# Feed-forward norm: reciprocal root of the row sums deferred into the first up-projection, with the scratch tags reassigned to suit

A Trainium2 kernel in Tile, reviewed for correctness before it was run.

## The reference

~~~python
import math
import jax, jax.numpy as jnp
from jax import lax
import numpy as np
D_MODEL = 2048
BATCH = 1
SEQ = 256
DEPTH = 1
DEC_BATCH = 8
DEC_SEQ = 8
PAST_LEN = 1024
PAGE_SIZE = 128
D_CONV = D_MODEL // 2
CONV_WIDTH = 3
HEAD_DIM = 64
N_HEADS = (D_MODEL // 2) // HEAD_DIM
N_KV_HEADS = N_HEADS // 4
GROUP = N_HEADS // N_KV_HEADS
D_ATTN = N_HEADS * HEAD_DIM
D_KV = N_KV_HEADS * HEAD_DIM
WINDOW = 128
NUM_BUCKETS = 32
MAX_DISTANCE = 128
D_FF = -(-8 * D_MODEL // (3 * 256)) * 256
EPS = 1e-6
SPLIT_SIZES = (D_CONV, D_CONV, D_CONV, D_ATTN, D_KV, D_KV, D_MODEL, D_MODEL)
D_IN_PROJ = 3 * D_CONV + D_ATTN + 2 * D_KV + 2 * D_MODEL
kernel_name = 'hybrid_shortconv_swa_sink_decoder_step'
def rms_norm(x, g):
    xf = x.astype(jnp.float32)
    y = xf * lax.rsqrt(jnp.mean(xf * xf, axis=-1, keepdims=True) + EPS)
    return (y * g.astype(jnp.float32)).astype(x.dtype)
def t5_bucket(dist):
    dist = jnp.maximum(dist, 0)
    max_exact = NUM_BUCKETS // 2
    ratio = jnp.log(jnp.maximum(dist, 1).astype(jnp.float32) / max_exact) / math.log(MAX_DISTANCE / max_exact)
    large = max_exact + (ratio * (NUM_BUCKETS - max_exact)).astype(jnp.int32)
    large = jnp.minimum(large, NUM_BUCKETS - 1)
    return jnp.where(dist < max_exact, dist, large)
def window_attend(q, k, v, dist, valid, rel_bias, sinks):
    s = jnp.einsum('...qhgd,...shd->...hgqs', q, k).astype(jnp.float32) * (HEAD_DIM ** -0.5)
    bias = rel_bias.astype(jnp.float32)[t5_bucket(dist)]
    bias = jnp.moveaxis(bias, -1, 0).reshape(N_KV_HEADS, GROUP, dist.shape[0], dist.shape[1])
    s = jnp.where(valid, s + bias, -jnp.inf)
    sink = sinks.astype(jnp.float32).reshape(N_KV_HEADS, GROUP, 1, 1)
    m = jnp.maximum(jnp.max(s, axis=-1, keepdims=True), sink)
    p = jnp.exp(s - m)
    p = p / (jnp.sum(p, axis=-1, keepdims=True) + jnp.exp(sink - m))
    return jnp.einsum('...hgqs,...shd->...qhgd', p.astype(v.dtype), v)
def prompt_attention(q, k, v, rel_bias, sinks):
    b, t = q.shape[0], q.shape[1]
    nb = t // WINDOW
    qb = q.reshape(b, nb, WINDOW, N_KV_HEADS, GROUP, HEAD_DIM)
    kc = k.reshape(b, nb, WINDOW, N_KV_HEADS, HEAD_DIM)
    vc = v.reshape(b, nb, WINDOW, N_KV_HEADS, HEAD_DIM)
    kb = jnp.concatenate([jnp.concatenate([jnp.zeros_like(kc[:, :1]), kc[:, :-1]], axis=1), kc], axis=2)
    vb = jnp.concatenate([jnp.concatenate([jnp.zeros_like(vc[:, :1]), vc[:, :-1]], axis=1), vc], axis=2)
    qi = jnp.arange(WINDOW)[:, None]
    kj = jnp.arange(2 * WINDOW)[None, :]
    dist = qi + WINDOW - kj
    in_win = (dist >= 0) & (dist < WINDOW)
    key_pos = jnp.arange(nb)[:, None, None] * WINDOW - WINDOW + kj[None]
    valid = (in_win[None] & (key_pos >= 0))[:, None, None]
    o = window_attend(qb, kb, vb, dist, valid, rel_bias, sinks)
    return o.reshape(b, t, D_ATTN)
def sample_attention(q, k, v, k_win, v_win, rel_bias, sinks):
    b, t = q.shape[0], q.shape[1]
    wc = k_win.shape[1]
    kf = jnp.concatenate([k_win.astype(k.dtype), k], axis=1)
    vf = jnp.concatenate([v_win.astype(v.dtype), v], axis=1)
    dist = jnp.arange(t)[:, None] + wc - jnp.arange(wc + t)[None, :]
    valid = (dist >= 0) & (dist < WINDOW)
    o = window_attend(q.reshape(b, t, N_KV_HEADS, GROUP, HEAD_DIM), kf, vf, dist, valid, rel_bias, sinks)
    return o.reshape(b, t, D_ATTN), kf[:, -wc:], vf[:, -wc:]
def short_conv(u, prev, w):
    t = u.shape[1]
    full = jnp.concatenate([prev.astype(u.dtype), u], axis=1)
    out = w[0] * full[:, 0:t]
    for j in range(1, CONV_WIDTH):
        out = out + w[j] * full[:, j:j + t]
    return out, full[:, -(CONV_WIDTH - 1):]
def decoder_layer(x, conv_prev, k_win, v_win, rel_bias, w_in, w_conv, w_conv_out, sinks,
                  w_attn_out, w_o, g_mix, g_ffn, w_gate, w_up, w_down):
    b, t = x.shape[0], x.shape[1]
    xn = rms_norm(x, g_mix)
    z = xn @ w_in
    parts = []
    start = 0
    for size in SPLIT_SIZES:
        parts.append(z[..., start:start + size])
        start += size
    b_gate, c_gate, h_conv, q, k, v, gate_c, gate_a = parts
    u = c_gate * h_conv
    if conv_prev is None:
        conv_prev = jnp.zeros((b, CONV_WIDTH - 1, D_CONV), x.dtype)
    conv_out, conv_state = short_conv(u, conv_prev, w_conv)
    y_conv = (b_gate * conv_out) @ w_conv_out
    k = k.reshape(b, t, N_KV_HEADS, HEAD_DIM)
    v = v.reshape(b, t, N_KV_HEADS, HEAD_DIM)
    if k_win is None:
        attn = prompt_attention(q, k, v, rel_bias, sinks)
        wc = min(WINDOW, t)
        k_state, v_state = k[:, t - wc:], v[:, t - wc:]
    else:
        attn, k_state, v_state = sample_attention(q, k, v, k_win, v_win, rel_bias, sinks)
    y_attn = attn @ w_attn_out
    merged = jax.nn.sigmoid(gate_c) * y_conv + jax.nn.sigmoid(gate_a) * y_attn
    h = x + merged @ w_o
    hn = rms_norm(h, g_ffn)
    h = h + (jax.nn.silu(hn @ w_gate) * (hn @ w_up)) @ w_down
    return h, conv_state, k_state, v_state
def setup_inputs(seed: int = 0) -> dict:
    key = jax.random.key(seed)
    ks = jax.random.split(key, 20)
    f32 = jnp.float32
    wc = min(WINDOW, PAST_LEN)
    def nrm(k, shape, scale):
        return jax.random.normal(k, shape, f32) * scale
    return {
        'x_prompt': nrm(ks[0], (BATCH, SEQ, D_MODEL), 1.0),
        'x_sample': nrm(ks[1], (DEC_BATCH, DEC_SEQ, D_MODEL), 1.0),
        'cache_k': nrm(ks[2], (DEPTH, DEC_BATCH, wc, N_KV_HEADS, HEAD_DIM), 1.0),
        'cache_v': nrm(ks[3], (DEPTH, DEC_BATCH, wc, N_KV_HEADS, HEAD_DIM), 1.0),
        'state_conv': nrm(ks[4], (DEPTH, DEC_BATCH, CONV_WIDTH - 1, D_CONV), 1.0),
        'rel_bias': nrm(ks[5], (NUM_BUCKETS, N_HEADS), 0.5),
        'w_in': nrm(ks[6], (DEPTH, D_MODEL, D_IN_PROJ), D_MODEL ** -0.5),
        'w_conv': nrm(ks[7], (DEPTH, CONV_WIDTH, D_CONV), CONV_WIDTH ** -0.5),
        'w_conv_out': nrm(ks[8], (DEPTH, D_CONV, D_MODEL), D_CONV ** -0.5),
        'sinks': nrm(ks[9], (DEPTH, N_HEADS), 0.5),
        'w_attn_out': nrm(ks[10], (DEPTH, D_ATTN, D_MODEL), D_ATTN ** -0.5),
        'w_o': nrm(ks[11], (DEPTH, D_MODEL, D_MODEL), D_MODEL ** -0.5),
        'g_mix': 1.0 + nrm(ks[12], (DEPTH, D_MODEL), 0.02),
        'g_ffn': 1.0 + nrm(ks[13], (DEPTH, D_MODEL), 0.02),
        'w_gate': nrm(ks[14], (DEPTH, D_MODEL, D_FF), D_MODEL ** -0.5),
        'w_up': nrm(ks[15], (DEPTH, D_MODEL, D_FF), D_MODEL ** -0.5),
        'w_down': nrm(ks[16], (DEPTH, D_FF, D_MODEL), D_FF ** -0.5),
        'g_final': 1.0 + nrm(ks[17], (D_MODEL,), 0.02),
    }
def reference(x_prompt, x_sample, cache_k, cache_v, state_conv, rel_bias, w_in, w_conv, w_conv_out,
              sinks, w_attn_out, w_o, g_mix, g_ffn, w_gate, w_up, w_down, g_final):
    hp, hs = x_prompt, x_sample
    kp_l, vp_l, cp_l, ks_l, vs_l, cs_l = [], [], [], [], [], []
    for l in range(DEPTH):
        lw = (w_in[l], w_conv[l], w_conv_out[l], sinks[l], w_attn_out[l], w_o[l],
              g_mix[l], g_ffn[l], w_gate[l], w_up[l], w_down[l])
        hp, cp, kp, vp = decoder_layer(hp, None, None, None, rel_bias, *lw)
        hs, cs, ksm, vsm = decoder_layer(hs, state_conv[l], cache_k[l], cache_v[l], rel_bias, *lw)
        kp_l.append(kp); vp_l.append(vp); cp_l.append(cp)
        ks_l.append(ksm); vs_l.append(vsm); cs_l.append(cs)
    y_prompt = rms_norm(hp, g_final)
    y_sample = rms_norm(hs, g_final)
    return (y_prompt, y_sample, jnp.stack(kp_l), jnp.stack(vp_l), jnp.stack(cp_l),
            jnp.stack(ks_l), jnp.stack(vs_l), jnp.stack(cs_l))
_drawn_inputs = setup_inputs
def setup_inputs(seed=0):
    import zlib
    import numpy as np
    out = dict(_drawn_inputs(seed))
    spreads = {}
    factors = {'sinks': 8.0, 'g_ffn': 4.149, 'g_final': 2.825}
    for name, (base, spread) in spreads.items():
        noise = np.random.default_rng([zlib.crc32(name.encode()), seed]).standard_normal(out[name].shape)
        drawn = base * np.exp(spread * noise) if base else spread * noise
        out[name] = __import__('jax').numpy.asarray(drawn.astype(out[name].dtype))
    for name, factor in factors.items():
        out[name] = (out[name] * factor).astype(out[name].dtype)
    return out
~~~

## The kernel before

This version passed the check below.

Parts that the change does not touch are left out, as marked.

~~~python
import math
from contextlib import ExitStack
import concourse.bass as bass
import concourse.tile as tile
from concourse import mybir
from concourse._compat import with_exitstack
F32 = mybir.dt.float32
F32R = mybir.dt.float32r
AF = mybir.ActivationFunctionType
ALU = mybir.AluOpType
AX = mybir.AxisListType
PSUM = bass.MemoryType.PSUM
D = 2048
TP, NB, TS = 256, 8, 8
T = TP + NB * TS
DC = 1024
NH, NKV, HD, GRP = 16, 4, 64, 4
DKV = NKV * HD
WIN = 128
NBK = 32
FF = 5632
EPS = 1e-6
NEG = -1.0e30
P = 128
KC = D // P
CW = 256
KT = 4
O_B, O_C, O_H, O_Q = 0, DC, 2 * DC, 3 * DC
O_GC = O_Q + NH * HD
O_GA = O_GC + D
EL = 384
VX = 16 + KC * T
LAG = 3
VW = 16
E0 = D - 512
TR = T - P
NS = 5
JS = T // NS
NP = 8
JT = T // NP
JR = P // NP
JM = 2 * JT - JR
XB = [1] * 4 + [2] * 6
LEAD_X, LEAD_C, LEAD_A, LEAD_M, LEAD_F, LEAD_L = 16, 8, 8, 24, 0, 36
LEAD_W = 4
TOK = [(0, 128), (128, 128), (256, 64)]
@with_exitstack
def hybrid_layer(ctx: ExitStack, tc: tile.TileContext, a: dict, o: list):
# ... lines 49 to 53 left out
    cst = ctx.enter_context(tc.tile_pool(name="cst", bufs=1))
    wp = ctx.enter_context(tc.tile_pool(name="wp", bufs=3))
    wk = ctx.enter_context(tc.tile_pool(name="wk", bufs=2))
    acc = ctx.enter_context(tc.tile_pool(name="acc", bufs=4, space=PSUM))
    aux_p = ExitStack()
    spare_bank = [None, 0]
    aux = [aux_p.enter_context(tc.tile_pool(name="aux", bufs=4, space=PSUM))]
    dr = ctx.enter_context(tc.tile_pool(name="dr", bufs=1, space=bass.MemoryType.DRAM))
    def ps_acc(name):
        if spare_bank[0]:
            spare_bank[1] += 1
            if spare_bank[1] % 5 == 1:
                return spare_bank[0].tile([P, 512], F32, tag="fifth", name=name)
        return acc.tile([P, 512], F32, tag="acc", name=name)
    def ps_aux(name):
        return aux[0].tile([P, 512], F32, tag="aux", name=name)
# ... lines 70 to 78 left out
    UL = TP + 2 + NB * (TS + 2)
    def tmp(tag, name):
        return wk.tile([P, UL], F32, tag=tag, name=u(name))
    def raw_tile():
        return wp.tile([P, KT, CW], F32, tag="wraw", name=u("wraw"), bufs=4)
# ... lines 84 to 95 left out
    def row_tiles(pool, names, n, lead, tiles=None):
        step = n * JS + 16
        tiles = tiles or [pool.tile([P, row_size(n, lead)], F32R, tag=n_, name=n_) for n_ in names]
        return [rows_in(t, lead, step, lambda k: k * JS) for t in tiles]
    def part_tiles():
        hi = wp.tile([P, KT, CW], F32R, tag="whi", name=u("whi"), bufs=3)
        lo = wp.tile([P, KT, CW], F32R, tag="wlo", name=u("wlo"), bufs=3)
# ... lines 103 to 132 left out
    def passes(order, end):
        seq, low = [], []
        for k, c in order:
            if end and low and low[-1][1] != c:
                seq, low = seq + low, []
            seq += [(k, c, 0), (k, c, 1)]
            low.append((k, c, 2))
            if len(low) > LAG:
                seq.append(low.pop(0))
        return seq + low
    def in_turn(order, wide):
# ... lines 144 to 154 left out
    def down_parts():
        tiles = (wp.tile([P, KT * CW + 64], F32R, tag=t, name=u(t), bufs=3) for t in ("whi", "wlo"))
        return [t[:, LEAD_W:LEAD_W + KT * CW].rearrange("p (k n) -> p k n", k=2) for t in tiles]
    def product(load, nk, xh, xl, name, tiles=None, loaded=None):
        ps = [ps_acc(u(name)) for _ in range(2)]
        k0 = 0
        for n in tiles or [min(KT, nk - k) for k in range(0, nk, KT)]:
# ... lines 162 to 167 left out
            for k, c, i in passes(order, k0 + n == nk):
                kc = k0 + k
                w, x = ((hi, xh), (hi, xl), (lo, xh))[i]
                weigh(
                    ps[c][:, :T], w[:, k, c * P:(c + 1) * P], x(kc),
                    start=(kc == 0 and i == 0), stop=(kc == nk - 1 and i == 2),
                )
            k0 += n
# ... lines 176 to 180 left out
    def two_parts(src, tags=("ta", "tb")):
        n = src.shape[-1]
        hi, lo = (wk.tile([P, UL], F32R, tag=t, name=u("part"))[:, :n] for t in tags)
        nc.scalar.activation(hi, src, AF.Copy)
        nc.vector.tensor_sub(lo, src, hi.bitcast(F32))
        return hi, lo
    def over_partitions(out, parts):
        for i, x in enumerate(parts):
            nc.tensor.matmul(out, ones_r, x, start=i == 0, stop=i == 1)
# ... lines 190 to 192 left out
    def blocks_out(dst, src, name="scr"):
        scr = dr.tile(list(src.shape), F32, tag=f"scr{src.shape[1] * src.shape[2]}", name=u(name), bufs=2)
        nc.gpsimd.dma_start(scr, src)
        for b, to in enumerate(dst):
            nc.gpsimd.dma_start(to, scr[:, b].rearrange("(a i) m -> i a m", a=4))
    ident = cst.tile([P, P], F32, name="ident")
    ones = cst.tile([P, 1], F32, name="ones")
    ones_r = cst.tile([P, P], F32R, name="ones_r")
    nc.vector.memset(ones, 1.0)
    nc.vector.tensor_copy(ones_r, ones.to_broadcast([P, P]))
    st_sb = cst.tile([P, 8, 2 * NB], F32, name="st_sb")
    sink_bc = cst.tile([P, NH], F32, name="sink_bc")
    nsink = cst.tile([P, NH], F32, name="nsink")
    sink_s = cst.tile([P, 1], F32, name="sink_s")
    bias_s = cst.tile([P, WIN + TS], F32, name="bias_s")
    blk = cst.tile([64, NB], F32, name="blk")
    rb = cst.tile([P, T], F32, name="rb")
    rbsq = cst.tile([P, T], F32, name="rbsq")
    def rstd_of(ss, shape, name, pool, out=None):
        v = pool.tile(shape, F32, tag=f"rs_v{shape[1]}", name=u(name))
        nc.vector.tensor_scalar(v, ss, 1.0 / D, EPS, op0=ALU.mult, op1=ALU.add)
        return inv_root(v, shape, name, pool, out)
    def inv_root(v, shape, name, pool, out=None):
        s = pool.tile(shape, F32, tag=f"rs_s{shape[1]}", name=u(name))
        r = pool.tile(shape, F32, tag=f"rs_r{shape[1]}", name=u(name))
# ... lines 218 to 224 left out
    xp = ctx.enter_context(tc.tile_pool(name="xp", bufs=1))
    H_STEP = KC // 2 * JM + 16
    H_LOW = NP * H_STEP + LEAD_L
    X1 = H_LOW + KC // 2 * P + 92
    def x_tiles(name):
        return [xp.tile([P, X1], F32R, tag=t, name=f"{name}_{t}") for t in ("xh", "xl")]
    xh, xl = row_tiles(None, (), KC, LEAD_X, x_tiles("x"))
    xv = xp.tile([P, VX + 56], F32, name="xv")
    g_mix, g_ffn, wcv, g_fin = xv[:, 0:VW], xv[:, VX:VX + 16], xv[:, VX + 16:VX + 40], xv[:, VX + 40:]
    hT = xv[:, VW:VX].rearrange("p (k t) -> p k t", k=KC)
    e_scr = dr.tile([NH, EL], F32, name="e_scr")
# ... lines 236 to 238 left out
    zz = zp.enter_context(tc.tile_pool(name="zz", bufs=1, side="right"))
    qs = zz.tile([P, 2, NB, GRP * TS], F32, name="qs")
    kT = zz.tile([P, 2, T], F32, name="kT")
    vT = zz.tile([P, 2, T], F32, name="vT")
    vn = [zz.tile([P, DKV], F32, name=f"vn{t}") for t in range(3)]
    xacc = zz.tile([P, T], F32, name="xacc")
    rel = zz.tile([NBK, NH], F32, name="rel")
    oh = zz.tile([NBK, WIN], F32, name="oh")
    rel_r = zz.tile([NBK, 2, NH], F32R, name="rel_r")
    oh_r = zz.tile([NBK, WIN], F32R, name="oh_r")
    sp = ExitStack()
    st = sp.enter_context(tc.tile_pool(name="st", bufs=1))
    def x_load(i, eng=nc.sync):
        c0, c1 = (VW + sum(XB[:j]) * T if 0 < j < len(XB) else j and VX + 56 for j in (i, i + 1))
        return eng.dma_start(xv[:, c0:c1], a["x_v"][:, c0:c1])
    x_load(0)
    first_w = wp.tile([P, KT // 2, 2 * DKV], F32, tag="wraw", name="first_w", bufs=4)
# ... lines 256 to 258 left out
    first_root = st.tile([P, 1], F32, name="first_root")
# ... lines 260 to 278 left out
    CK = 2 * DKV
    pairs = {0: first_w}
    def load_kv(k0, n):
        if k0 - k0 % 2 not in pairs:
            pairs[k0] = wp.tile([P, KT // 2, CK], F32, tag="wraw", name=u("wraw"), bufs=4)
# ... lines 284 to 289 left out
        hi = wp.tile([P, KT // 2, CK], F32R, tag="whi", name=u("whi"), bufs=3)
        lo = wp.tile([P, KT // 2, CK], F32R, tag="wlo", name=u("wlo"), bufs=3)
# ... lines 292 to 302 left out
    def kv_product(tiles, x_after):
# ... lines 304 to 306 left out
        for i, n in enumerate(tiles):
# ... lines 308 to 315 left out
            if k0 + n == KC:
                order.sort(key=lambda kc: kc[1])
            seq = passes(order, k0 + n == KC)
            if i == 0:
                seq.sort(key=lambda kcm: kcm[2])
            for k, c, m in seq:
                kc = k0 + k
                if k0 and (k, c, m) == (0, 3 if n > 1 else 1, 0) and k0 + n < KC:
                    for kk in range(tiles[i + 1]):
                        x_prep(k0 + n + kk)
                    tick()
                w, x = ((hi, xh), (hi, xl), (lo, xh))[m]
                weigh(
                    ps[c][:, :T], w[:, k, c * P:(c + 1) * P], x(kc),
                    start=(kc == 0 and m == 0), stop=(kc == KC - 1 and m == 2),
                )
            k0 += n
            if i == 0:
                tick()
        return ps
    sk = a["sinks"]
    gate = st.tile([P, 1], F32, name="gate")
    def small_loads():
        behind = nc.gpsimd.tensor_copy(gate, xh(7)[:, 0, 0:1].bitcast(F32))
        with after(behind):
            nc.gpsimd.dma_start(rel, a["rel_bias"])
            nc.gpsimd.dma_start(oh, a["c_onehot"])
            nc.gpsimd.dma_start(sink_bc, sk[0].partition_broadcast(P))
            nc.gpsimd.dma_start(sink_s, bass.AP(sk.tensor, sk.offset, [[1, NH], [0, TS], [1, 1]]))
            nc.gpsimd.dma_start(st_sb, a["state_t"])
            nc.gpsimd.dma_start(blk, a["c_block"])
    def squares(*chunks):
        for k in chunks:
            t = tmp("t" + "abcd"[k % 4], "sq")[:, :T] if k else xacc
            nc.scalar.activation(t, hT[:, k, :], AF.Square)
            if k:
                nc.vector.tensor_add(xacc, xacc, t)
    def start_rest():
        yield
        squares(0)
        yield
        squares(1)
        yield
        squares(2)
        yield
        squares(3)
        for k in range(4, 12, 2):
            yield
            if k == 6:
                small_loads()
            squares(k, k + 1)
    side_work[0] = start_rest()
    ps_kv = kv_product([1] * 4 + [2] * 6, {i: (i + 1,) for i in range(1, 9)})
    for _ in side_work[0]:
        pass
    for c in range(2):
        nc.scalar.activation(kT[:, c, :], ps_kv[c][:, :T], AF.Copy)
    for c in range(2):
        nc.scalar.activation(vT[:, c, :], ps_kv[2 + c][:, :T], AF.Copy)
    sp.close()
    class spare:
        @staticmethod
        def tile(shape, dtype, tag, name):
            return tmp({"v": "tb", "s": "tc", "r": "td"}[tag[3]], name)[:, :shape[1]]
    def first_norm():
        squares(12, 13, 14, 15)
        nc.vector.tensor_scalar(nsink, sink_bc, -1.0, None, op0=ALU.mult)
        e_sb = pr.tile([P, 2, 2 * WIN], F32, tag="w", name="e_sb", bufs=1).rearrange("p g k -> p (g k)")[:NH, :EL]
        nc.vector.memset(e_sb, NEG)
        parts = two_parts(xacc)
        nc.vector.tensor_copy(oh_r, oh)
        nc.scalar.activation(rel_r[:, 0], rel, AF.Copy)
        nc.vector.tensor_sub(rel_r[:, 1], rel, rel_r[:, 0].bitcast(F32))
        yield
        prb, pe_ = ps_aux("prb"), ps_aux("pe_")
        for i in range(2):
            nc.tensor.matmul(pe_[:NH, :WIN], rel_r[:, i], oh_r, start=i == 0, stop=i == 1)
        over_partitions(prb[:, :T], parts)
        rstd_of(prb[:, :T], [P, T], "r1", spare, out=rb)
        for z in (vT, kT):
            for c in range(2):
                nc.vector.tensor_mul(z[:, c, :], z[:, c, :], rb)
        nc.vector.tensor_mul(rbsq, rb, rb)
        nc.vector.tensor_copy(e_sb[:, WIN - 1:2 * WIN - 1], pe_[:NH, :WIN])
        nc.gpsimd.dma_start(e_scr, e_sb)
        nc.gpsimd.dma_start(
            bias_s, bass.AP(e_scr.tensor, e_scr.offset + WIN - TS, [[EL, NH], [1, TS], [1, WIN + TS]])
        )
        for _ in range(3):
            yield
    yp = ExitStack()
    yy = yp.enter_context(tc.tile_pool(name="yy", bufs=1))
    cv_h, cv_l = row_tiles(yy, ("cv_h", "cv_l"), 8, LEAD_C)
    at_row = 2 * NS * JS + JS
    at_t = yy.tile([P, LEAD_A + 8 * at_row + 16], F32R, name="at_t")
    def at_rows(part):
        return [rows_in(at_t, LEAD_A + ch * at_row, 2 * JS + 16, lambda _: part * JS)(0) for ch in range(8)]
    at_h, at_l = (rows.__getitem__ for rows in (at_rows(0), at_rows(1)))
    g18 = yy.tile([P, 8, 2 + 2 * NB], F32, name="g18")
    pr_p = ExitStack()
    pr = pr_p.enter_context(tc.tile_pool(name="pr", bufs=1, side="right"))
    k2 = pr.tile([P, NKV, 2, TP], F32R, name="k2")
    k2h, k2l = k2[:, :, 0], k2[:, :, 1]
    sides = pr.tile([P, 2, WIN], F32, name="sides")
    nc.gpsimd.memset(sides, 1.0)
    nc.gpsimd.affine_select(
        out=sides[:, 0], in_=sides[:, 0], compare_op=ALU.is_ge, fill=0.0, base=-1, pattern=[[-1, WIN]],
        channel_multiplier=1,
    )
    nc.gpsimd.tensor_tensor(sides[:, 1], sides[:, 1], sides[:, 0], op=ALU.subtract)
    def q2(ch, par):
        o = LEAD_A + ch * at_row + par * TP
        return at_t[:, o:o + TP]
    def kv_natural():
        x1, x2 = (
            pr.tile([P, 4, 4 * 32], F32, tag="pT", name=u("x"), bufs=5).rearrange("p a b -> p (a b)")[:, :512].rearrange(
                "p (b m) -> p b m", m=64
            ) for _ in range(2)
        )
        def turned(x, src):
            nc.vector.transpose(
                x.rearrange("p b (j f) -> p j b f", j=2), src.rearrange("p j (b t) -> p j b t", t=32)
            )
        turned(x1, vT[:, :, 0:TP])
        turned(x2[:, 0:6], kT[:, :, P:T])
        turned(x2[:, 6:8], vT[:, :, TP:T])
        yield
        kn = [pr.tile([P, 4, WIN], F32, tag="s", name=u("kn"), bufs=2).rearrange("p g k -> p (g k)") for _ in range(2)]
        rows = [x.rearrange("p (a m) -> p a m", m=64) for x in (*vn, *(x[:, DKV:] for x in kn))]
        part = lambda t, b: rows[t][32 * b:32 * b + 32]
        blocks_out([part(t, b) for t in range(2) for b in range(4)], x1)
        blocks_out([*(part(3, b) for b in range(4)), *(part(t, b) for t in (4, 2) for b in range(2))], x2)
        yield
        yield
# ... lines 450 to 469 left out
    def bias_load(kv, gp):
        bias = pr.tile([P, 2, 2 * WIN], F32, tag="bias", name=u("bias"), bufs=2)
# ... lines 472 to 478 left out
    def prompt_scores(kv, gp, bias):
        j, par = kv // 2, kv % 2
        s = pr.tile([P, 4, WIN], F32, tag="s", name=u("s"), bufs=2)
# ... lines 482 to 492 left out
        w = pr.tile([P, 2, 2 * WIN], F32, tag="w", name=u("w"), bufs=1)
# ... lines 494 to 499 left out
    def prompt_softmax(kv, gp, s):
        h0 = kv * GRP + gp * 2
        mx = wk.tile([P, 2, 2], F32, tag="mx", name=u("mx"))
        den = wk.tile([P, 2, 2], F32, tag="den", name=u("den"))
        es = wk.tile([P, 2, 2], F32, tag="es", name=u("es"))
# ... lines 505 to 517 left out
    def prompt_norm(n, s, den, es):
# ... lines 519 to 522 left out
        x = pr.tile([P, 4 * WIN], F32, tag="x", name=u("x"), bufs=1) if n % 2 else vT.rearrange("p c t -> p (c t)")
# ... lines 524 to 527 left out
        pt = pr.tile([P, 4, 4 * 32], F32, tag="pT", name=u("pT"), bufs=5)
        blocks_out([pt[32 * b:32 * b + 32] for b in range(4)], x)
        return pt
    def prompt_sides(n, pt):
        last2 = pt[:, :, 64:].rearrange("p a (g j) -> p a g j", g=2)
        if n % 4 < 2:
            pm = pr.tile([P, 4, 64], F32, tag="pm", name=u("pm"), bufs=2)
# ... lines 535 to 560 left out
    def prompt_attention():
# ... lines 562 to 564 left out
        for i in range(len(units) + 3):
# ... lines 566 to 575 left out
            yield
            if i >= 4 and i % 4 == 2:
                for n in (i - 5, i - 3):
                    kv, gp = units[n]
# ... lines 580 to 585 left out
    def sample_attention(sm):
        kf = sm.tile([P, NB, 2, W2], F32, name="kf")
        for h in range(0, NB, 2):
            nc.gpsimd.dma_start(kf[:, h:h + 2, :, 0:WIN], a["cache_kt"][:, h:h + 2])
        s = sm.tile([P, NB, W2], F32, name="s_s")
# ... lines 591 to 596 left out
        for base in range(0, NB, 3):
            ps = ps_aux(u("pss"))
            n = min(3, NB - base)
            for b in range(base, base + n):
# ... lines 601 to 615 left out
        def vals(b):
            cv = sm.tile([P, DKV], F32, tag="ckv", name=u("cv"), bufs=8)
# ... lines 618 to 620 left out
        mx = wk.tile([P, NB], F32, tag="smx", name="smx")
        den = wk.tile([P, NB], F32, tag="sden", name="sden")
        es = wk.tile([P, NB], F32, tag="ses", name="ses")
# ... lines 624 to 637 left out
        pn = sm.tile([P, NB, TS], F32, name="pnew")
# ... lines 639 to 642 left out
        pns = sm.tile([64, 4, 32], F32, name="pns")
        ptw = sm.tile([P, NKV, NB * 32], F32, name="ptw")
# ... lines 645 to 655 left out
        ptn = sm.tile([64, NB, P], F32, name="ptn")
# ... lines 657 to 703 left out
    def attention():
        yield from prompt_attention()
        pr_p.close()
        with tc.tile_pool(name="sm", bufs=1, side="right") as sm:
            yield from sample_attention(sm)
    def q_out(j, gp, ps):
        for c in range(2):
            g = gp * 2 + c
            t = tmp("ta", "qt")[:, :TP]
            nc.vector.scalar_tensor_tensor(t, ps[c][:, :TP], HD ** -0.5, rb[:, :TP], op0=ALU.mult, op1=ALU.mult)
            for par in range(2):
# ... lines 715 to 723 left out
    for j in range(2):
        for gp in range(2):
            if (j, gp) == (1, 0):
                once("plain")
            ps = in_pair(O_Q + (j * 2 + gp) * CW, "q")
            pending.append(lambda j=j, gp=gp, ps=ps: q_out(j, gp, ps))
    side_work[0] = attention()
    for cp in range(4):
        c_sb = []
        ps = in_pair(O_C + cp * CW, "C")
        for c in range(2):
            t = tmp("ta", "csb")
            nc.vector.tensor_mul(t[:, :T], ps[c][:, :T], rbsq)
            c_sb.append(t)
        ps = in_pair(O_H + cp * CW, "H")
        conv = []
        for c in range(2):
            ch = cp * 2 + c
            ue = tmp("tb", "ue")
            us = ue[:, TP + 2:UL].rearrange("p (b t) -> p b t", b=NB)
            nc.gpsimd.memset(ue[:, 0:2], 0.0)
# ... lines 745 to 751 left out
            nc.gpsimd.tensor_copy(g18[:, ch, 2:].rearrange("p (b j) -> p b j", b=NB), us[:, :, TS:])
            cv = tmp("tc", "cv")
            n = UL - 2
            nc.scalar.activation(cv[:, :n], ue[:, 0:n], AF.Copy, scale=wcv[:, ch:ch + 1])
# ... lines 756 to 762 left out
            nc.gpsimd.tensor_tensor(cs, cs, rb[:, TP:T].rearrange("p (b t) -> p b t", b=NB), op=ALU.mult)
            conv.append((cv, cs))
        ps = in_pair(O_B + cp * CW, "B")
        for c in range(2):
            ch = cp * 2 + c
            cv, cs = conv[c]
            t = tmp("td", "bc")
            nc.vector.tensor_mul(t[:, :TP], ps[c][:, :TP], cv[:, :TP])
            nc.vector.tensor_mul(
# ... lines 772 to 780 left out
    mm = mp_.enter_context(tc.tile_pool(name="mm", bufs=1, side="right"))
# ... lines 782 to 787 left out
    for mp in range(8):
        c0 = mp * CW
        sg = {}
        for nm, off, tag in (("gc", O_GC, "ta"), ("ga", O_GA, "tb")):
            ps = in_pair(off + c0, nm)
            for c in range(2):
                t = tmp(tag, nm)[:, :T]
                nc.vector.tensor_mul(t, ps[c][:, :T], rb)
                nc.scalar.activation(t, t, AF.Sigmoid)
# ... lines 797 to 812 left out
    hp = ctx.enter_context(tc.tile_pool(name="hp", bufs=1))
    hacc = hp.tile([P, T], F32, name="hacc")
    rb2 = placed(hp.tile([P, T + 56], F32, name="rb2")[:, 0:T])
# ... lines 816 to 819 left out
    def h_low(k):
        o = H_LOW + k % (KC // 2) * P
        return hx[k // (KC // 2)][:, o:o + P]
    def parts_of(row):
        return placed(row[:, 0:P]), placed(row[:, P:])
    def h_parts(k):
        return parts_of(hT[:, k, :])
    later = []
    def h_rows(k):
        row, g = h_move(k), g_ffn[:, k:k + 1]
        for src, hi, lo in zip(
            h_parts(k), (row[:, :, 0:JR], row[:, :, JR:JT]), (placed(h_low(k)), row[:, :, JT:])
        ):
            last["hi"] = nc.scalar.activation(hi, src, AF.Copy, scale=g)
            last["lo"] = nc.vector.scalar_tensor_tensor(lo, src, g, hi.bitcast(F32), op0=ALU.mult, op1=ALU.subtract)
    for mp in range(8):
# ... lines 836 to 840 left out
        for c in range(2):
            k = mp * 2 + c
            nc.vector.tensor_add(hT[:, k, :], ps[c][:, :T], hT[:, k, :])
            if k == 0:
                nc.gpsimd.tensor_tensor(hacc, hT[:, k, :], hT[:, k, :], op=ALU.mult)
            else:
                t = tmp("tc", "sq")[:, :T]
                nc.gpsimd.tensor_tensor(t, hT[:, k, :], hT[:, k, :], op=ALU.mult)
                nc.gpsimd.tensor_tensor(hacc, hacc, t, op=ALU.add)
            if mp < 7:
                pending.append(lambda k=k: h_rows(k))
            else:
                later.append((1 + c, lambda k=k: h_rows(k)))
    mp_.close()
    aux_p.close()
    spare_bank[0] = ctx.enter_context(tc.tile_pool(name="fifth", bufs=1, space=PSUM))
    aux[0] = ctx.enter_context(tc.tile_pool(name="aux2", bufs=2, space=PSUM))
    row_p = ctx.enter_context(tc.tile_pool(name="row_p", bufs=1, space=PSUM))
    rowacc = row_p.tile([P, 512], F32, name="rowacc")
    fp = ctx.enter_context(tc.tile_pool(name="fp", bufs=1))
    op = ctx.enter_context(tc.tile_pool(name="op", bufs=1))
    FH = (28, 16)
    A_ALL = NP * (FH[0] * JM + 32) + LEAD_L + FH[0] * P
    ylow = op.tile([P, E0], F32, name="ylow")
    def a_rows(half):
        nf = FH[half]
        groups = 4 if half else 2
        per = nf // groups
        step = per * JM + 16
        flat = fp.tile([P, LEAD_F + A_ALL + 32], F32R, tag="at", name=u("a_t"))[:, LEAD_F:]
# ... lines 871 to 874 left out
        low, first = (lambda k, e=e: flat[:, e + k * P:e + (k + 1) * P] for e in ends[:2])
        return move, low, first, flat[:, ends[2]:] if half else None
    def walked(hi):
        rows = placed(fp.tile([P, NP * (2 * 64 + 16)], F32R, tag="walk", name=u("walk"), bufs=2))[:, :, 0:128]
# ... lines 879 to 888 left out
    def prepare(n):
        while len(ready) < n:
# ... lines 891 to 893 left out
            raw = wp.tile([P, 2, 512], F32, tag="wraw", name=u("wraw"), bufs=4)
            nc.sync.dma_start(raw, w[:, k:k + 2, :])
            hi, lo = down_parts()
            with after(*(last[n] for n in ("taken",) if n in last)):
                split_to(hi, lo, raw)
            ready.append((hi, lo, walked(hi)))
    def by_four(name, nk, move, low_of, low, low_stop=True):
        ps = [ps_acc(u(name)) for _ in range(4)]
        sets = [[k] for k in range(0, nk, 2)]
        sets[-2:] = [sets[-2] + sets[-1]]
        for i, k0s in enumerate(sets):
# ... lines 905 to 915 left out
            for at, (k, c, m) in enumerate(with_rows(order, 2 if end else 4, k0s[0], (4, 8))):
                if end and at == 18:
                    prepare(1)
                cs = slice(c * P, (c + 1) * P)
# ... lines 920 to 923 left out
                elif m == 1:
                    nc.tensor.matmul(
                        turns(placed(low)), low_of(k), turns(walks_of[k]), start=k == 0, stop=k == nk - 1 and low_stop
                    )
                elif m == 2:
# ... lines 929 to 931 left out
                    )
            while later and later[0][0] <= i:
                with after(last["lo"], last["hi"], last["mm"]):
                    later.pop(0)[1]()
            if pending and (end or i == 3):
                with after(last["lo"], last["hi"], last["mm"]):
                    pending.pop(0)()
        return ps
    def down(half, c0):
        low = ps_aux(u("dl")) if c0 < E0 else rowacc
        ps = by_four("dn", FH[half], a_move, a_low, low, c0 < E0)
        mark["out"] = []
        for c in range(4):
            k = c0 // P + c
            got, (first, rest) = placed(ps[c]), h_parts(k)
            nc.vector.tensor_add(first, first, got[:, :, 0:JR])
            nc.vector.tensor_add(rest, rest, got[:, :, JR:JT])
            mark["out"].append(nc.vector.tensor_add(rest, rest, got[:, :, JT:]))
        if c0 < E0:
            ys = ylow[:, c0:c0 + 512].rearrange("p (a c f) -> p c a f", a=4, c=4)
            got = low.rearrange("p (c a f) -> p c a f", a=4, c=4)
            if half == 0:
                nc.scalar.activation(ys, got, AF.Copy)
            else:
                nc.vector.tensor_add(ys, got, ys)
    for half in range(2):
        f0 = 0 if half == 0 else FH[0]
        nf = FH[half]
        a_move, a_low, a_first, free = a_rows(half)
        def taken(ps, tags):
            got = []
            for c in range(4):
                t = placed(tmp(tags[c // 2], "go")[:, :T])
                nc.vector.tensor_copy(t, placed(ps[c])[:, :, 0:JT])
                last["taken"] = nc.vector.tensor_add(t[:, :, JR:], t[:, :, JR:], placed(ps[c])[:, :, JT:])
                got.append(t)
            return got
        def low_turned(low):
            x = op.tile([P, 512], F32, tag="jk", name=u("jk")).rearrange("p (b m) -> p b m", b=4)
            nc.vector.transpose(
                x.rearrange("p b (c t) -> p c b t", c=4), low.rearrange("p (c b f) -> p c b f", c=4, b=4)
            )
            blocks_out([x[32 * b:32 * b + 32] for b in range(4)], x)
            return x.rearrange("p a (c h j) -> p c a h j", c=4, h=2)
        def add_low(t, x, c):
            first = t[:, :, 0:JR].rearrange("p (a h) j -> p a h j", a=4)
            nc.vector.tensor_add(first, first, x[:, c])
        def gate_done(c, t, x):
            add_low(t, x, c)
            t2 = placed(tmp("tb", "sg")[:, :T])
            nc.vector.tensor_mul(t, t, rb2)
            last["sig"] = last["hi"] = nc.scalar.activation(t2, t, AF.Sigmoid)
            nc.vector.tensor_mul(t, t, t2)
            last["lo"] = nc.vector.tensor_mul(t, t, rb2)
        def up_done(c, t, x, f, g):
            add_low(t, x, c)
            nc.vector.tensor_mul(t, t, g)
            row = a_move(f)
            last["hi"] = nc.scalar.activation(row[:, :, 0:JT], t, AF.Copy)
            nc.vector.tensor_sub(row[:, :, JT:], t[:, :, JR:], row[:, :, JR:JT].bitcast(F32))
            last["lo"] = nc.vector.tensor_sub(placed(a_low(f)), t[:, :, 0:JR], row[:, :, 0:JR].bitcast(F32))
            if half == 1:
                nc.scalar.activation(placed(a_first(f)), t[:, :, 0:JR], AF.Copy)
        def four(do, at=(3, 4, 5, 6)):
            later.extend((at[c], lambda c=c: do(c)) for c in range(4))
        for f in range(0, nf, 4):
            low = ps_aux(u("gl"))
            ps = by_four("fg", KC, h_move, h_low, low)
            if half == 0 and f == 0:
                pss = ps_aux("pss2")
                over_partitions(pss[:, :T], two_parts(hacc, ("tc", "td")))
                r2 = rstd_of(pss[:, :T], [P, T], "r2", spare)
                for to, part in zip((rb2[:, :, 0:JR], rb2[:, :, JR:]), parts_of(r2)):
                    nc.vector.tensor_copy(to, part)
            gs, x = taken(ps, ("ta", "td")), low_turned(low)
            four(lambda c, gs=gs, x=x: gate_done(c, gs[c], x))
            low = ps_aux(u("ul"))
            ps = by_four("fu", KC, h_move, h_low, low)
            us, x = taken(ps, ("tb", "tc")), low_turned(low)
            four(
                lambda c, f=f, gs=gs, us=us, x=x: up_done(c, us[c], x, f + c, gs[c]),
                (3, 3, 4, 4) if half and f + 4 == nf else (3, 4, 5, 6),
            )
        if half == 1:
            ya = xp.tile([P, 2, D], F32, tag="xh", name="ya")
            y0, gfb = ya[:, 0, :], ya[:, 1, :]
            nc.gpsimd.dma_start(gfb, a["g_final"].partition_broadcast(P))
            ssf = op.tile([P, 5], F32, name="ssf")
            yacc = op.tile([P, TR], F32, name="yacc")
            def row_squares(i, src):
                jk = op.tile([P, 512], F32, tag="jk", name=u("jk"))
                nc.scalar.activation(
                    jk[:, :src.shape[-1]], src, AF.Square, scale=D ** -0.5, accum_out=ssf[:, i:i + 1]
                )
            turned = {}
            def rows_turned(c0):
                x = op.tile([P, 512], F32, tag="jk", name=u("jk")).rearrange("p (b m) -> p b m", b=4)
                nc.vector.transpose(
                    x.rearrange("p b (c f) -> p c b f", c=4),
                    hT[:, c0 // P:c0 // P + 4, 0:P].rearrange("p c (b t) -> p c b t", b=4),
                )
                blocks_out([x[32 * b:32 * b + 32] for b in range(4)], x)
                turned[c0] = x.rearrange("p b m -> p (b m)")
            def rows_of(c0):
                y = y0[:, c0:c0 + 512]
                nc.gpsimd.tensor_tensor(y, turned.pop(c0), ylow[:, c0:c0 + 512], op=ALU.add)
                row_squares(c0 // 512, y)
                nc.gpsimd.tensor_tensor(y, y, gfb[:, c0:c0 + 512], op=ALU.mult)
            def rest_square(k):
                sq = tmp("td", "sq")[:, :TR] if k else yacc
                nc.scalar.activation(sq, hT[:, k, P:T], AF.Square)
                return sq
            def rest_factor(k):
                rest = hT[:, k, P:T]
                last["hi"] = nc.scalar.activation(rest, rest, AF.Copy, scale=g_fin[:, k:k + 1])
            def rest_of(chunks):
                for k in chunks:
                    sq = rest_square(k)
                    if k:
                        nc.vector.tensor_add(yacc, yacc, sq)
                    rest_factor(k)
            warm = op.tile([P, 1], F32, name="warm")
            eps = op.tile([P, 1], F32, name="eps")
            nc.vector.memset(eps, EPS)
            nc.vector.memset(ssf[:, 3:4], EPS)
            with after(last["sig"]):
                nc.scalar.activation(warm, ones, AF.Abs_reciprocal_sqrt)
        for c0 in range(0, D if half == 0 else E0, 512):
            down(half, c0)
            if half == 1:
                with after(mark["out"][-1]):
                    rows_turned(c0)
                pending.append(lambda c0=c0: rest_of(range(c0 // P, c0 // P + 4)))
                pending.append(lambda c0=c0: rows_of(c0))
    nf = FH[1]
    es = slice(E0, D)
    held = []
    more = xp.tile([P, 5 * KT * CW + 64], F32R, tag="xl", name="more")
    blocks = [
# ... lines 1071 to 1073 left out
    for j in range(nf // 2):
        raw = wp.tile([P, 2, 512], F32, tag="wraw", name=u("wraw"), bufs=4)
# ... lines 1076 to 1086 left out
    for i, ks in enumerate(sets):
# ... lines 1088 to 1091 left out
        for k, c, m in in_turn(order, 1 if end else 4):
            cs = slice(c * P, (c + 1) * P)
            if m == 0:
                nc.tensor.matmul(
                    turns(placed(ps[c])[:, :, JR:]), held[k][0][:, cs], turns(a_move(k)[:, :, JR:]),
                    start=k == 0, stop=k == nf - 1,
                )
            elif m == 2:
# ... lines 1100 to 1102 left out
                )
        if pending and i in (3, 5):
            with after(last["lo"], last["mm"]):
                pending.pop(0)()
    sqs = []
    for c in range(4):
        k = E0 // P + c
        got, (first, rest) = placed(ps[c]), h_parts(k)
        with after(*(last[n] for n in ("lo", "out") if n in last)):
            nc.vector.tensor_add(rest, rest, got[:, :, JR:JT])
            last["out"] = nc.vector.tensor_add(rest, rest, got[:, :, JT:])
        sqs.append(rest_square(k))
        with after(last["out"]):
            if c:
                last["out"] = nc.vector.tensor_add(yacc, yacc, sqs[c - 1])
            if c < 2:
                last["out"] = nc.vector.tensor_add(first, first, got[:, :, 0:JR])
    last["out"] = nc.vector.tensor_add(yacc, yacc, sqs[3])
    for c in (2, 3):
        first, _ = h_parts(E0 // P + c)
        nc.vector.tensor_add(first, first, placed(ps[c])[:, :, 0:JR])
    for c in range(4):
        rest_factor(E0 // P + c)
    for k in range(nf):
        for m, x in enumerate((a_first(k), a_low(k))):
            last["mm"] = nc.tensor.matmul(rowacc, x, held[k][0], start=False, stop=k == nf - 1 and m == 1)
        if k == 3:
            with after(last["mm"]):
# ... lines 1131 to 1137 left out
    rf, v, t = (op.tile([P, TR], F32, name=n) for n in ("rf", "rv", "rt"))
# ... lines 1139 to 1150 left out
    s3, v, r = (op.tile([P, 1], F32, name=n) for n in ("s3", "vf", "rr"))
    with after(*ahead):
        nc.vector.tensor_reduce(s3, ssf[:, 0:4], axis=AX.X, op=ALU.add)
    row_squares(4, rowacc)
    part = ssf[:, 4:5]
    nc.scalar.activation(r, part, AF.Abs_reciprocal_sqrt, bias=s3)
    nc.vector.tensor_scalar(v, part, s3, -0.5, op0=ALU.add, op1=ALU.mult)
    nc.vector.scalar_tensor_tensor(v, r, r, v, op0=ALU.mult, op1=ALU.mult)
    nc.vector.scalar_tensor_tensor(r, v, 1.5, r, op0=ALU.add, op1=ALU.mult)
# ... lines 1160 to 1175 left out
_INS = ['x_v', 'cache_k', 'cache_kt', 'cache_v', 'state_t', 'rel_bias', 'w_in', 'w_kv',
        'w_conv_out', 'sinks', 'w_attn_out', 'w_o', 'w_gate', 'w_up', 'w_down', 'g_final']
_OUTS = [(P, D), (P, KC, T - P), (1, 1, WIN, NKV, HD), (1, 1, WIN, NKV, HD),
         (1, NB, WIN, NKV, HD), (1, NB, WIN, NKV, HD), (P, 8, 2 + 2 * NB)]
def _bucket(dist):
    half = NBK // 2
    if dist < half:
        return dist
    return min(half + int(math.log(dist / half) / math.log(WIN / half) * (NBK - half)), NBK - 1)
def kernel(**inputs):
    import numpy as _np
# ... lines 1187 to 1196 left out
    def by_feature(rows):
        return _np.asarray(rows).T.reshape(-1, P, rows.shape[0]).transpose(1, 0, 2)
    x = _np.concatenate([_np.asarray(inputs[n]).reshape(-1, D) for n in ("x_prompt", "x_sample")])
    vec = _np.concatenate([_np.asarray(inputs[n]).reshape(-1, P) for n in ("g_mix", "g_ffn", "w_conv", "g_final")])
# ... lines 1201 to 1203 left out
    def by_block(w, n=CW):
        return w.reshape(-1, P, w.shape[1] // n, n).transpose(2, 1, 0, 3)
    w = _np.asarray(inputs["w_in"])[0]
    heads = _np.arange(NH * HD).reshape(2, 2, 4, HD).transpose(0, 2, 1, 3).reshape(-1)
# ... lines 1208 to 1222 left out
    for name, v in [(n, inputs[n]) for n in _INS] + [("c_onehot", onehot), ("c_block", block)]:
        v = _np.ascontiguousarray(v)
        arrays[f"in_{name}_dram"] = v
        args[name] = nc.dram_tensor(f"in_{name}_dram", v.shape, _mybir.dt.from_np(v.dtype), kind="ExternalInput").ap()
    for i, shape in enumerate(_OUTS):
        outs.append(nc.dram_tensor(f"out_{i}_dram", shape, F32, kind="ExternalOutput").ap())
# ... lines 1229 to 1241 left out
~~~

## The change

The second RMS norm's factor `rb2` is not needed until the first gate block is finished, so its chain of small Vector and Scalar instructions need not stand between the first gate projection and the first up projection. The sum over partitions stays where it was. The root and the copies into `rb2` move to `root_of_rows`, queued through `later` after the first weight set of the up projection, so the gate results leave PSUM sooner. The split of `hacc` and the root's scratch use tags `tb` and `tc`, which leaves `ta` and `td` to the gate results.

~~~diff
--- before.py
+++ after.py
@@ -375,9 +375,9 @@
     sp.close()
     class spare:
         @staticmethod
         def tile(shape, dtype, tag, name):
-            return tmp({"v": "tb", "s": "tc", "r": "td"}[tag[3]], name)[:, :shape[1]]
+            return tmp({"v": "tb", "s": "tc", "r": "tc"}[tag[3]], name)[:, :shape[1]]
     def first_norm():
         squares(12, 13, 14, 15)
         nc.vector.tensor_scalar(nsink, sink_bc, -1.0, None, op0=ALU.mult)
         e_sb = pr.tile([P, 2, 2 * WIN], F32, tag="w", name="e_sb", bufs=1).rearrange("p g k -> p (g k)")[:NH, :EL]
@@ -991,20 +991,23 @@
             nc.vector.tensor_sub(row[:, :, JT:], t[:, :, JR:], row[:, :, JR:JT].bitcast(F32))
             last["lo"] = nc.vector.tensor_sub(placed(a_low(f)), t[:, :, 0:JR], row[:, :, 0:JR].bitcast(F32))
             if half == 1:
                 nc.scalar.activation(placed(a_first(f)), t[:, :, 0:JR], AF.Copy)
+        def root_of_rows():
+            r2 = rstd_of(pss[:, :T], [P, T], "r2", spare)
+            for to, part in zip((rb2[:, :, 0:JR], rb2[:, :, JR:]), parts_of(r2)):
+                nc.vector.tensor_copy(to, part)
         def four(do, at=(3, 4, 5, 6)):
             later.extend((at[c], lambda c=c: do(c)) for c in range(4))
         for f in range(0, nf, 4):
             low = ps_aux(u("gl"))
             ps = by_four("fg", KC, h_move, h_low, low)
             if half == 0 and f == 0:
                 pss = ps_aux("pss2")
-                over_partitions(pss[:, :T], two_parts(hacc, ("tc", "td")))
-                r2 = rstd_of(pss[:, :T], [P, T], "r2", spare)
-                for to, part in zip((rb2[:, :, 0:JR], rb2[:, :, JR:]), parts_of(r2)):
-                    nc.vector.tensor_copy(to, part)
+                over_partitions(pss[:, :T], two_parts(hacc, ("tb", "tc")))
             gs, x = taken(ps, ("ta", "td")), low_turned(low)
+            if half == 0 and f == 0:
+                later.append((0, root_of_rows))
             four(lambda c, gs=gs, x=x: gate_done(c, gs[c], x))
             low = ps_aux(u("ul"))
             ps = by_four("fu", KC, h_move, h_low, low)
             us, x = taken(ps, ("tb", "tc")), low_turned(low)
~~~

## The check

The check is the build for the chip, then a run in the instruction-level simulator with its race detector on. The run must end, and the outputs must be finite and agree with the reference within bounds. The ways it can end:

A. it passes
B. a data race: two accesses to the same memory (SBUF, PSUM or DRAM) that nothing orders, a PSUM bank conflict among them
C. a semaphore race: a wait that different increments can meet, or an increment or clear that is not ordered with a wait and can change what the wait sees
D. deadlock or hang: instructions wait on each other for ever, whether the build finds the cycle, the simulator stops, or the run times out
E. NaN or inf turns up in an output or on the way
F. wrong values: finite, but they differ from the reference by more than the check allows
G. a read of memory that was never written or still holds another tile's data, or an access out of bounds
H. the build refuses the kernel: no space, an operand or instruction that the hardware rules do not allow, or a check of the builder such as low-precision accumulation
I. the chip stops the program with an error

## The review, before the run

The change moves work in program order and reassigns scratch tags. The main risks are a slot cycle in `wk`, PSUM tile `pss2` living longer, and `rb2` being read before it is written.

**Order of `rb2`.** `later.append((0, root_of_rows))` comes before `four(...)`, whose entries carry 3, 4, 5, 6. The list must be empty at that point. The only earlier entries are `h_rows(14)` and `h_rows(15)`, at 1 and 2. With KC = 16, `by_four` has seven sets (i = 0..6), so the `fg` call pops both. In `fu`, i = 0 pops the root and i = 3 pops the first `gate_done`, the first reader of `rb2`. Writes are therefore traced before reads, and Tile orders them. Neither `h_rows` nor `taken` nor `low_turned` reads `rb2`.

**PSUM `aux2`, two banks.** First writes come in the order `gl`, `pss2`, `ul`. `ul` is first written in set 0 of `fu`, before the root is traced, so `pss2` is still held then. `ul` needs the bank of `gl`, whose only reader is the transpose in `low_turned(low)`, traced before `fu`. Two banks suffice. The next `gl` comes after `tensor_scalar` has read `pss2`. Pools total 4 + 1 + 2 + 1 = 8 banks, unchanged.

**Scratch tags, two slots each, around f = 0.**
- `tb`: `hi` (dead after `over_partitions`), `v` (dead at the end of the root), four `sg`, then two `us`. At most two are live.
- `tc`: `lo` (dead after `over_partitions`), `s` and `r`, then two `us`. `s` and `r` fill both slots. `r` is read last by the copies to `rb2`, at i = 0; the `us` tiles are written only after `fu` ends.
- `ta`, `td`: two `gs` each, held until `up_done` in the next `fg`. The next `gs` tiles follow that call.

Every reuse waits only on accesses traced earlier, so no slot cycle can form.

**The other user of `spare`.** `first_norm` calls `rstd_of(..., spare, out=rb)`, so its `r` also moves to `tc`. That call has no yield inside, so `s` and `r` live within one segment. The earlier `tc` tile is the square for k = 14, already added into `xacc`. `cv` in the convolution loop comes later. `q_out` shows only `ta`. Two slots suffice here too.

**Issue edges.** The root is traced under `after(last["lo"], last["hi"], last["mm"])`. All three keys exist, because `fg` already used the same line at i = 1. The edges point to instructions traced earlier. The root has no TensorE work, and its Vector and Scalar edges lead to instructions that the latest `prepare` traced. The new code sets none of the `last` entries `lo`, `hi` and `mm`, so later edges on them keep their targets.

**Scoping.** `pss` is a local of the enclosing function, assigned before the call. `rb2`, `parts_of`, `rstd_of` and `spare` are visible there too. `r2` becomes local to `root_of_rows`; no visible line outside uses it. The conditions on `half` and `f` match, so the root runs exactly once.

**Dtypes, shapes and numerics.** `two_parts` still writes both parts as F32R for the matmul. Tags hold [P, 338] 4-byte words, so no tile grows. The arithmetic of the root and both copies to `rb2` are the same expressions as before. The changed lines introduce no unwritten read: `pss[:, :T]` is fully written by `over_partitions`.

**Engine and bank conflicts.** VectorE reads `pss2` while TensorE writes `ul` and the accumulators, all in different banks.

**Least trust.** The place is `tc` under `spare`: `s` and `r` now take both slots, so one `tc` tile held across either call would close a cycle if its last read depends on that call's result. The tail of `inv_root` is not shown, but `spare` accepts only tags for v, s and r, and no visible line holds a `tc` tile across either call.

Chances: A 93%, B 1%, C 0.5%, D 2.5%, E 0.5%, F 1%, G 0.5%, H 0.8%, I 0.2%.

Forecast: A

## The result

The version passed the check. It also gave the right result on a Trainium2 chip.

## An earlier try

An earlier version of this change deadlocked:

~~~text
DeadlockException: Deadlock detected!
Tile ya_14731 (needed by I-14732, InstDMACopy from kernel.py::1021) is waiting for a slot of tag 'xh' of pool 'xp' (bufs=1); all of that tag's slots are held by h_xh_6452.
Tile r2_1006_1007_7858 (needed by I-7860, InstReciprocal from kernel.py::219) is waiting for a slot of tag 'td' of pool 'wk' (bufs=2); all of that tag's slots are held by go_989_7810, go_990_7813.
Tile wraw_1067_8206 (needed by I-8207, InstDMACopy from kernel.py::895) is waiting for a slot of tag 'wraw' of pool 'wp' (bufs=4); all of that tag's slots are held by wraw_1051_8097, wraw_1055_8123, wraw_1059_8149, wraw_1063_8175.
Tile go_1043_8081 (needed by I-8082, InstTensorCopy from kernel.py::965) is waiting for a slot of tag 'tc' of pool 'wk' (bufs=2); all of that tag's slots are held by go_1042_8078, r2_1004_1005_7857.
Tile whi_1060_8151 (needed by I-8153, InstActivation from kernel.py::105) is waiting for a slot of tag 'whi' of pool 'wp' (bufs=3); all of that tag's slots are held by whi_1036_8042, whi_1052_8099, whi_1056_8125.
[cut]
~~~

From that version to this one:

~~~diff
--- before.py
+++ after.py
@@ -370,19 +370,19 @@
         pass
     for c in range(2):
         nc.scalar.activation(kT[:, c, :], ps_kv[c][:, :T], AF.Copy)
     for c in range(2):
         nc.scalar.activation(vT[:, c, :], ps_kv[2 + c][:, :T], AF.Copy)
     sp.close()
     class spare:
         @staticmethod
         def tile(shape, dtype, tag, name):
-            return tmp({"v": "tb", "s": "tc", "r": "td"}[tag[3]], name)[:, :shape[1]]
+            return tmp({"v": "tb", "s": "tc", "r": "tc"}[tag[3]], name)[:, :shape[1]]
     def first_norm():
         squares(12, 13, 14, 15)
         nc.vector.tensor_scalar(nsink, sink_bc, -1.0, None, op0=ALU.mult)
         e_sb = pr.tile([P, 2, 2 * WIN], F32, tag="w", name="e_sb", bufs=1).rearrange("p g k -> p (g k)")[:NH, :EL]
         nc.vector.memset(e_sb, NEG)
         parts = two_parts(xacc)
         nc.vector.tensor_copy(oh_r, oh)
         nc.scalar.activation(rel_r[:, 0], rel, AF.Copy)
         nc.vector.tensor_sub(rel_r[:, 1], rel, rel_r[:, 0].bitcast(F32))
@@ -997,19 +997,19 @@
             for to, part in zip((rb2[:, :, 0:JR], rb2[:, :, JR:]), parts_of(r2)):
                 nc.vector.tensor_copy(to, part)
         def four(do, at=(3, 4, 5, 6)):
             later.extend((at[c], lambda c=c: do(c)) for c in range(4))
         for f in range(0, nf, 4):
             low = ps_aux(u("gl"))
             ps = by_four("fg", KC, h_move, h_low, low)
             if half == 0 and f == 0:
                 pss = ps_aux("pss2")
-                over_partitions(pss[:, :T], two_parts(hacc, ("tc", "td")))
+                over_partitions(pss[:, :T], two_parts(hacc, ("tb", "tc")))
             gs, x = taken(ps, ("ta", "td")), low_turned(low)
             if half == 0 and f == 0:
                 later.append((0, root_of_rows))
             four(lambda c, gs=gs, x=x: gate_done(c, gs[c], x))
             low = ps_aux(u("ul"))
             ps = by_four("fu", KC, h_move, h_low, low)
             us, x = taken(ps, ("tb", "tc")), low_turned(low)
             four(
                 lambda c, f=f, gs=gs, us=us, x=x: up_done(c, us[c], x, f + c, gs[c]),
~~~

## Which parts matter

Each of these was run through the same check:

- the change without its part at lines 379 to 379 (from `return tmp({"v": "tb", "s": "tc", "r": "td"}[tag[3]], name)[:, :shape[`) of the kernel before: deadlocked ("DeadlockException: Deadlock detected! / Tile ya_14731 (needed by I-14732, InstDMACopy from kernel.py::1021) is waiting for a slot of tag 'xh' of pool 'xp' (bufs=1); all of that tag's slots are held by h_xh_6452. / Tile r2_1006_1007_7858 (needed by I-7860, InstReciprocal from kernel.py::219) is waiting for a slot of tag 'td' of pool 'wk' (bufs=2); all of that tag's slots are held by go_989_7810, go_990_7813.")
- the change without its part at lines 1002 to 1007 (from `over_partitions(pss[:, :T], two_parts(hacc, ("tc", "td")))`) of the kernel before: passed the check

## Why

**The tag of `r`.** This is the riskiest place, and the runs decide it. In code order:

- After the first `fg`, `gs, x = taken(ps, ("ta", "td"))` first writes the gate results. By `tags[c // 2]`, c = 2 and 3 fill both slots of `td`.
- In `fu`, at i = 0, `while later and later[0][0] <= i` pops `root_of_rows`.
- From i = 3 it pops `gate_done`, which reads `rb2`.
- In the next `fg` it pops `up_done`, whose `nc.vector.tensor_mul(t, t, g)` is the last reader of the gate results.

Had `r` stayed on `td`, its first write would wait for a slot freed only by that `up_done`. The `gate_done` steps before it need `rb2`, which is copied from `r`. That is a cycle.

The earlier try printed it: `r2_1006_1007_7858`, for an `InstReciprocal`, waits on `td`, held by `go_989_7810` and `go_990_7813`. These fit the only two `td` gate tiles of the trip f = 0 of half 0, the only trip on which the root runs. The version with only the `spare` line left as before shows the same waiter and holders.

In the passing version `{"v": "tb", "s": "tc", "r": "tc"}` sends `r` to `tc`.

**Two slots of `tc`.** The tile `lo` of the `hacc` split is read by `over_partitions`, traced before the root. Then `s` and `r` may be live together and fill both slots. The next `tc` tiles are the up results of `taken(ps, ("tb", "tc"))`, first written after `fu` returns, when `s` and `r` have no reader left to come. Every wait points backwards. In the failed try, `go_1043_8081` waits on `tc`, held by `go_1042_8078` and `r2_1004_1005_7857`. That is consistent with `s` stuck behind the blocked reciprocal.

**The other caller.** `first_norm` uses `spare` too, with `out=rb`. Its `s` and `r` come without a `yield` between them, and the whole kernel passed with them there.

**The split of `hacc`.** The tags `("tb", "tc")` alone do not remove the deadlock: the run that kept them and left `r` on `td` deadlocked. The run without the part at lines 1002 to 1007, which brings back `("tc", "td")` and the root in its old place, passed; it undoes the deferral as well, so it does not test the split's tags alone. With `r` on `tc`, nothing traced later holds a slot that the early root needs. That range reaches the place of the added `later.append`, between lines 1006 and 1007, so the root most likely ran once there. The passing tags combined with the old split and only a deferred root were not run. By the code, `lo` on `td` is read before `taken` writes, so that should pass too.

**Order of `rb2`.** `later.append((0, root_of_rows))` stands before `four(...)`. The loop looks only at the head of `later`. Had the append followed `four`, the head would carry 3, and `gate_done` would read `rb2` before it was written. Not run.

**Bank of `pss2`.** `aux2` has two banks. First writes run `gl`, `pss2`, `ul`. The tile `ul` needs only `gl`'s bank, whose reader in `low_turned(low)` is traced before `fu`. The next `gl` comes after the root has read `pss2`. Until the root has read it, `pss2` leaves one bank of `aux2` for the other tiles.

**Not settled.** The message's tail is cut. The other waits it lists (`ya`, `wraw`, `whi`) fit as consequences of the stuck root, but nothing isolates each. Whether the move saves time is not shown.

## On a chip

The printed result says the version also gave the right result on a Trainium2 chip, so the values are settled for that run. Nothing shown gives a chip time for either version, so the gain of the deferral stays open. For PSUM, the code puts the read of `pss2` and the write of `ul` in different banks of `aux2`; the Trainium skill, page "PSUM — Partial Sum Buffer", says that such accesses do not collide.

## The review in hindsight

The forecast was right. The deciding step was the lifetime list per tag together with "Every reuse waits only on accesses traced earlier, so no slot cycle can form." The lines for `td` ("held until `up_done` in the next `fg`") and for `tc` ("`s` and `r` fill both slots") are the facts that separate the passing version from the deadlocked ones. The count of seven sets and the order of the `later` entries also hold.

Two real gaps remain. The review recorded that `td` stays full through the root, yet did not say why moving `r` off `td` was necessary. It treated the edit to `spare` mainly as a side effect on `first_norm`. One more step, asking what `r` on `td` would wait for, would have shown the cycle through `gate_done` and `rb2`.

It then gave the least trust to `tc` under `spare`. The runs show that the sensitive choice was `td` against `tc` for `r`. The review also did not separate the change of `r`'s tag from the change of the split's tags. The run with only the `spare` line left as before kept the split's new tags and deadlocked, so those tags alone were not enough.

## What to carry to other kernels

When work is moved later in program order, list again which tiles hold every slot of each tag it writes at its new place, and find where each of those tiles is last read. If the last reads of all the holders of a tag depend on the moved work itself, the slots close a cycle, as `r` on `td` did here. Shared helpers that pick tags, such as `spare`, need the check for every caller. A long deadlock message lists many waits; look first for the one whose holders are released only by what the waiter produces.
